# A change to a kernel

A Trainium2 kernel in raw Bass. Each change is traced through the code before it is run; then its result is given, and at the end why.

## The inputs

From the reference program:

~~~python
D_MODEL = 2048
BATCH = 1
SEQ = 256
DEPTH = 2
N_MIXERS = 3
EPS = 1e-6
M_HEADS = 8
M_DV = D_MODEL // M_HEADS
M_DQK = M_DV // 2
M_CHUNK = 64
F_BIAS_INIT = 3.0
A_HEADS = 16
A_DHEAD = D_MODEL // A_HEADS
IDX_HEADS = 16
IDX_DIM = 64
TOPK_MAX = 256
Q_BLOCK = 128
CONV_WIDTH = 31
D_FF = 5632
FFN_CONV_WIDTH = 3
kernel_name = "hybrid_mlstm_dsa_conformer_convffn"
_drawn_inputs = setup_inputs
def setup_inputs(seed: int = 0) -> dict:
    key = jax.random.key(seed)
    ks = jax.random.split(key, 24)
    D = D_MODEL
    na, nb_, nc = n_layers_of(0), n_layers_of(1), n_layers_of(2)
    out_scale = (2 * DEPTH) ** -0.5
    def nrm(k, shape, scale):
        return jax.random.normal(k, shape, jnp.float32) * scale
    pa = 2 * M_HEADS * M_DQK + 2 * M_HEADS * M_DV + 2 * M_HEADS
    pb = A_HEADS * A_DHEAD + 2 * A_DHEAD + IDX_HEADS * IDX_DIM + IDX_DIM + IDX_HEADS
    gate_b = jnp.concatenate([nrm(ks[3], (na, M_HEADS), 0.1),
                              F_BIAS_INIT + nrm(ks[4], (na, M_HEADS), 0.1)], axis=-1)
    return {
        'x': nrm(ks[0], (BATCH, SEQ, D), 1.0),
        'mix_norm_g': 1.0 + nrm(ks[1], (DEPTH, D), 0.02),
        'ffn_norm_g': 1.0 + nrm(ks[2], (DEPTH, D), 0.02),
        'mlstm_w_in': nrm(ks[5], (na, D, pa), D ** -0.5),
        'mlstm_gate_b': gate_b,
        'mlstm_head_g': 1.0 + nrm(ks[6], (na, M_HEADS * M_DV), 0.02),
        'mlstm_w_out': nrm(ks[7], (na, M_HEADS * M_DV, D), (M_HEADS * M_DV) ** -0.5 * out_scale),
        'dsa_w_in': nrm(ks[8], (nb_, D, pb), D ** -0.5),
        'dsa_q_g': 1.0 + nrm(ks[9], (nb_, A_DHEAD), 0.02),
        'dsa_k_g': 1.0 + nrm(ks[10], (nb_, A_DHEAD), 0.02),
        'dsa_w_out': nrm(ks[11], (nb_, A_HEADS * A_DHEAD, D), (A_HEADS * A_DHEAD) ** -0.5 * out_scale),
        'conv_w_in': nrm(ks[12], (nc, D, 2 * D), D ** -0.5),
        'conv_dw_w': nrm(ks[13], (nc, CONV_WIDTH, D), CONV_WIDTH ** -0.5),
        'conv_dw_b': nrm(ks[14], (nc, D), 0.02),
        'conv_ln_g': 1.0 + nrm(ks[15], (nc, D), 0.02),
        'conv_ln_b': nrm(ks[16], (nc, D), 0.02),
        'conv_w_out': nrm(ks[17], (nc, D, D), D ** -0.5 * out_scale),
        'ffn_w_up': nrm(ks[18], (DEPTH, D, 2 * D_FF), D ** -0.5),
        'ffn_dw_w': nrm(ks[19], (DEPTH, FFN_CONV_WIDTH, 2 * D_FF), FFN_CONV_WIDTH ** -0.5),
        'ffn_w_down': nrm(ks[20], (DEPTH, D_FF, D), D_FF ** -0.5 * out_scale),
    }
def setup_inputs(seed=0):
    import zlib
    import numpy as np
    out = dict(_drawn_inputs(seed))
    spreads = {}
    factors = {'mix_norm_g': 3.073,
     'ffn_norm_g': 4.041,
     'mlstm_head_g': 6.163,
     'dsa_q_g': 8.0,
     'dsa_k_g': 8.0}
    for name, (base, spread) in spreads.items():
        noise = np.random.default_rng([zlib.crc32(name.encode()), seed]).standard_normal(out[name].shape)
        drawn = base * np.exp(spread * noise) if base else spread * noise
        out[name] = __import__('jax').numpy.asarray(drawn.astype(out[name].dtype))
    for name, factor in factors.items():
        out[name] = (out[name] * factor).astype(out[name].dtype)
    return out
~~~

## The kernel

This version passes the check below. Parts that the changes do not touch are left out, as marked.

~~~python
from contextlib import ExitStack
import numpy as np
import concourse.bass as bass
from concourse import mybir
F32 = mybir.dt.float32
F32R = mybir.dt.float32r
ALU = mybir.AluOpType
ACT = mybir.ActivationFunctionType
AX = mybir.AxisListType
P = 128
T = 256
D = 2048
KT = D // P
EPS = 1e-6
M_HEADS, DK, DV = 8, 128, 256
A_HEADS, DH = 16, 128
# ... lines 17 to 24 left out
BLK = 8
LEAD = 3
RING = 4
H_MLSTM = 0
H_WOUT0 = H_MLSTM + 12 * M_HEADS
H_FFN0 = H_WOUT0 + 2 * KT
H_DSA_QI = H_FFN0 + 24 * GROUPS
H_DSA_KV = H_DSA_QI + 16
H_DSA_Q = H_DSA_KV + 4
H_WOUT1 = H_DSA_Q + 2 * A_HEADS
# ... lines 35 to 37 left out
D_WOUT0 = D_MLSTM + 3 * M_HEADS
D_FFN0 = D_WOUT0 + KT // 2
D_DSA_QI = D_FFN0 + 8 * GROUPS
D_DSA_KV = D_DSA_QI + 4
D_DSA_Q = D_DSA_KV + 1
D_WOUT1 = D_DSA_Q + A_HEADS // 2
# ... lines 44 to 47 left out
C_DSA_KV = C_DSA_QI + 4
C_DSA_Q = C_DSA_KV + 1
C_FFN1 = C_DSA_Q + A_HEADS // 2
M_K, M_V, M_O, M_GATE = M_HEADS * DK, 2 * M_HEADS * DK, 2 * M_HEADS * DK + M_HEADS * DV, 2 * M_HEADS * (DK + DV)
# ... lines 52 to 57 stand in the diff
    with ctx:
        def sb(name, shape, dt=F32):
            return ctx.enter_context(nc.sbuf_tensor(name, shape, dt))
        def sem(name):
            return ctx.enter_context(nc.semaphore(name))
# ... lines 63 to 65 left out
        X = sb("X", [P, KT, T])
        xs = sb("xs", [P, KT, 2, T], F32R)
        mix = sb("mix", [P, KT, 2, T], F32R)
        hid = sb("hid", [P, GROUP, 2, T], F32R)
        rms_scale = sb("rms_scale", [P, T])
        ident = sb("ident", [P, P])
        ones = sb("ones", [P, T])
        neg_future = sb("neg_future", [P, T])
        mask_q = sb("mask_q", [P, 3 * P])
# ... lines 75 to 82 stand in the diff
        sq = sb("sq", [P, 4, T])
        sq_sum = sb("sq_sum", [P, 4, T])
        scratch = sb("scratch", [P, 7400])
        def part(at, *shape, rows=P):
            n = int(np.prod(shape))
            v = scratch[0:rows, at:at + n]
            if len(shape) == 2:
                v = v.rearrange("p (a b) -> p a b", a=shape[0])
            return v
# ... lines 92 to 101 left out
        E = part(3328, 3 * P)
# ... lines 103 to 110 stand in the diff
        gates = part(6160, T, rows=40)
        gA = part(6416, T, rows=M_HEADS)
# ... lines 113 to 117 left out
        QI = part(1280, 8, T)
# ... lines 119 to 125 left out
        KV = part(5168, 2, T)
        KN = part(5680, T)
# ... lines 128 to 140 stand in the diff
        CB = part(512, 2, T)
# ... lines 142 to 146 left out
        ps = ctx.enter_context(nc.psum_tensor("ps", [P, 8, 512], F32))
# ... lines 148 to 150 left out
        halves_used = sem("halves_used")
        psum_free = sem("psum_free")
        tails = sem("tails")
        chain = sem("chain")
# ... lines 155 to 167 left out
        squares = sem("squares")
# ... lines 169 to 177 stand in the diff
        side_tail = sem("side_tail")
# ... lines 179 to 194 left out
        s_ready = sem("s_ready")
# ... lines 196 to 204 stand in the diff
        kw_ready = sem("kw_ready")
# ... lines 206 to 210 left out
        relu_used = sem("relu_used")
# ... lines 212 to 227 stand in the diff
        exp_ready = sem("exp_ready")
# ... lines 229 to 231 left out
        pt_ready = sem("pt_ready")
# ... lines 233 to 246 left out
        w_out = [mlstm_w_out[0].rearrange("(k p) n -> p k n", p=P), dsa_w_out[0].rearrange("(k p) n -> p k n", p=P)]
# ... lines 248 to 250 left out
        def _(sp):
            def load(base, per, i, c, src, cols):
# ... lines 253 to 255 left out
                if first >= RING:
                    sp.wait_ge(halves_split, 2 * (number - RING) + 2)
                dst = raw[:, first % RING].rearrange("p (k n) -> p k n", n=cols)
                sp.dma_start(dst, src).then_inc(load_done[first % RING], 16)
# ... lines 260 to 265 stand in the diff
                pair(base, per, i, c + 2, w_in0, M_V + h * DV)
                pair(base, per, i, c + 4, w_in0, M_O + h * DV)
# ... lines 268 to 281 left out
            with sp.Fori(0, 3) as i:
                head(6, 12, i, 0, 2 * i + 1)
# ... lines 284 to 291 stand in the diff
                pair(H_DSA_QI // 2, 4, i, 2, w_in1, A_QI + i * 4 * P + 2 * P)
            pair(H_DSA_KV // 2, 4, 0, 0, w_in1, A_KV)
            with sp.Fori(0, 4) as i:
# ... lines 295 to 302 stand in the diff
                sp.dma_start(out[0, b * P:(b + 1) * P, :], x_tok[:, b]).then_inc(stored, 16)
# ... lines 304 to 328 left out
        def dve_split(dve, n, off):
            if n >= H_END:
                return
            dve.wait_ge(halves_hi, n + 1 + off)
            dve.tensor_tensor(split_half(w_lo, n), raw_half(n), split_half(w_hi, n).bitcast(F32), ALU.subtract).then_inc(halves_split, 1)
        @block.tensor
        def _(pe):
# ... lines 336 to 346 left out
            def half(n, off, j, bank, mv):
                pe.wait_ge(halves_split, n + 1 + off)
                for b in range(BLK):
                    k = BLK * j + b
                    mm = hi_lo(bank, w_hi[:, n % RING, b], w_lo[:, n % RING, b], mv[:, k], k == 0, k == KT - 1)
                mm.then_inc(halves_used, 1)
            def pair(n, off, d, doff, mv, before=(None,) * 4, wait_mv=None):
                bank = 2 * (d % 2)
                if d >= 2:
                    pe.wait_ge(psum_free, d - 1 + doff)
                for c in range(4):
                    if before[c]:
                        before[c]()
                    if wait_mv:
# ... lines 361 to 371 stand in the diff
                        pe.wait_ge(xs_ready, 4 * i + (2 if c == 0 else 4))
                return w
# ... lines 374 to 408 left out
            def head_values(h):
                pe.wait_ge(s_ready, h + 1)
                for j in range(2):
                    causal(6, j * T, V[:, 0, j * P:(j + 1) * P], V[:, 1, j * P:(j + 1) * P], S)
# ... lines 413 to 420 stand in the diff
                    for j in range(2):
                        mm = pe.transpose(ps[:, 4, s * DV + j * P:s * DV + (j + 1) * P],
                                          vT[:, j, s * P:(s + 1) * P], ident[:])
                mm.then_inc(v_turned, 1)
            def head(n, off, d, doff, h, prev):
                a = [None] * 12
                if prev is not None:
# ... lines 428 to 433 stand in the diff
            def turn_a():
                pe.wait_ge(a_ready, 1)
                for b in range(2):
# ... lines 437 to 462 stand in the diff
                        pe.wait_ge(xs_ready, 4 * norm + 2)
# ... lines 464 to 473 stand in the diff
                            half(n0 + 4 * q + c, off, c // 2, 2 * q + c % 2, xs)
                    for q in range(2):
                        for kk in range(2):
                            if q == 0:
                                pe.wait_ge(hid_ready, done + 2 * g + kk + 1)
                            for u in range(2):
# ... lines 480 to 488 left out
                                (mm if mm is not None else None).then_inc(halves_used, 1)
                group(n0, 0, d0, 0, 0, True)
                with pe.Fori(1, GROUPS) as g:
# ... lines 492 to 498 stand in the diff
                    mm = hi_lo(4, side_w_hi[:, k], side_w_lo[:, k], xs[:, k], k == 0, k == KT - 1)
                mm.then_inc(side_mm, 1)
# ... lines 501 to 506 left out
            def scores(t):
# ... lines 508 to 512 left out
                for b in range(2):
                    w = (b + 1) * P
                    for s in range(2):
                        mm = pe.matmul(ps[:, 4 + 2 * b + s, 0:w], QI[64 * s:64 * s + 64, t, b * P:(b + 1) * P],
                                       KI[64 * s:64 * s + 64, 0:w], start=True, stop=True)
                    mm.then_inc(score_mm, 1)
# ... lines 519 to 538 stand in the diff
                for a in range(2):
                    pe.matmul(ps[:, 5 + a, 0:P], QN[:, a, 0:P], KN[:, 0:P], start=True, stop=True)
                    mm = pe.matmul(ps[:, 5 + a, P:3 * P], QN[:, a, P:T], KN[:], start=True, stop=True)
                mm.then_inc(logit_mm, 1)
            def turn_probs(p):
                pe.wait_ge(probs_ready, p + 1)
                for a, bank in ((0, 7), (1, 5)):
                    for c in range(3):
                        mm = pe.transpose(ps[:, bank, c * P:(c + 1) * P], LM[:, a, c * P:(c + 1) * P], ident[:])
                mm.then_inc(probs_turned, 1)
            def values(p):
                pe.wait_ge(pt_ready, p + 1)
                pe.wait_ge(va_ready, 1)
                for a in range(2):
# ... lines 553 to 571 stand in the diff
                for r in range(4):
                    bank = 4 * b + r
                    for k in range(4):
                        mm = pe.transpose(ps[:, bank, k * P:(k + 1) * P], X[:, 4 * r + k, b * P:(b + 1) * P], ident[:])
                    mm.then_inc(y_turned, 1)
        @block.scalar
        def _(act):
# ... lines 579 to 612 left out
            def og_neg_exp(h):
                act.wait_ge(og_ready, h + 1)
                act.activation(HG[:], og[:], ACT.Exp, scale=-1.0).then_inc(og_exp, 1)
            def head_weights(h):
                act.wait_ge(qk_mm, h + 1)
                act.activation(em[:], ps[:, 4, T:2 * T], ACT.Copy).then_inc(em_ready, 1)
                act.wait_ge(e_ready, h + 1)
                act.activation(E[:], E[:], ACT.Exp).then_inc(w_ready, 1)
            def head_squares(h):
                act.wait_ge(h_ready, h + 1)
                act.activation(sq[:, 0:2], H[:], ACT.Square).then_inc(h_sq, 1)
            def head_hi(h):
                act.wait_ge(hg_ready, h + 1)
                act.activation(mix[:, bass.ds(2 * h, 2), 0], HG[:], ACT.Copy).then_inc(mix_hi, 1)
# ... lines 627 to 629 left out
            def head(n, off, c, coff, h, prev):
                bank0 = c % 2
                for k in range(12):
                    act_split(act, n + k + LEAD, off)
                    if prev is not None:
# ... lines 635 to 638 left out
                        if k == 3:
                            head_squares(prev)
# ... lines 641 to 647 stand in the diff
# ... lines 648 to 651 left out
# ... lines 652 to 665 stand in the diff
                    act.wait_ge(up_ready, count + 1)
# ... lines 667 to 749 left out
            def pt_copy(p):
                act.wait_ge(probs_turned, p + 1)
                act.activation(PT[:, 0], ps[:, 7, 0:3 * P], ACT.Copy)
                act.activation(PT[:, 1], ps[:, 5, 0:3 * P], ACT.Copy).then_inc(pt_ready, 1)
            def av_hi(p):
# ... lines 755 to 771 stand in the diff
            for k in range(4):
# ... lines 773 to 775 left out
# ... lines 776 to 787 stand in the diff
# ... lines 788 to 791 left out
            def link(ins):
                own.n += 1
                ins.then_inc(chain, 1)
                dve.wait_ge(chain, own.n + own.off)
# ... lines 796 to 811 left out
            def norm(i, g0):
                for r in range(4):
                    dve.wait_ge(xs_hi, 4 * i + r + 1)
                    for k in range(4 * r, 4 * r + 4):
                        ins = dve.scalar_tensor_tensor(xs[:, k, 1], X[:, k], vecs[:, g0 + k:g0 + k + 1],
# ... lines 817 to 821 left out
                    else:
                        ins = dve.tensor_tensor(sq_sum[:], sq_sum[:], sq[:], ALU.add)
                    ins.then_inc(squares_used, 1)
# ... lines 825 to 833 stand in the diff
            dve.tensor_copy(vecs[:], ps[:, 0, 0:V_ROWS])
# ... lines 835 to 845 left out
# ... lines 846 to 855 stand in the diff
            link(dve.tensor_copy(gF[:], gates[32:40]))
# ... lines 857 to 867 left out
            def head_rows_pick(h):
                if not isinstance(h, int) or h > 0:
                    dve.wait_ge(qk_mm, h)
                dve.tensor_scalar(head_rows[:], rows_m[:], ident[0:M_HEADS, bass.ds(h, 1)], None,
                                  ALU.mult).then_inc(rows_ready, 1)
            def head_exponent(h):
                dve.wait_ge(em_ready, h + 1)
                dve.scalar_tensor_tensor(E[:, 0:T], ps[:, 4, 0:T], a_tok[:, 0, bass.ds(h, 1)], neg_future[:],
                                         ALU.add, ALU.add)
                dve.scalar_tensor_tensor(E[:, T:T + P], ps[:, 4, P:T], a_tok[:, 1, bass.ds(h, 1)],
                                         neg_future[:, 0:P], ALU.add, ALU.add).then_inc(e_ready, 1)
            def head_s(h):
                dve.wait_ge(w_ready, h + 1)
                dve.scalar_tensor_tensor(S[:], ps[:, 5, 0:3 * P], float(DK ** -0.5), E[:], ALU.mult,
                                         ALU.mult).then_inc(s_ready, 1)
            def head_o(h):
                dve.wait_ge(og_exp, h + 1)
                link(dve.tensor_scalar(og[:], HG[:], 1.0, None, ALU.add))
                link(dve.reciprocal(og[:], og[:]))
            def head_h(h):
# ... lines 888 to 890 left out
                link(dve.reciprocal(den[:], den[:]))
# ... lines 892 to 908 stand in the diff
                dve.tensor_tensor(mix[:, bass.ds(2 * h, 2), 1], HG[:], mix[:, bass.ds(2 * h, 2), 0].bitcast(F32),
                                  ALU.subtract).then_inc(mix_ready, 1)
            def head(n, off, c, coff, h, prev):
                for k in range(12):
                    dve_split(dve, n + k + LEAD, off)
                    if prev is not None:
# ... lines 915 to 918 left out
                        if k == 2:
                            head_s(prev)
                            head_o(prev)
# ... lines 922 to 936 stand in the diff
                    if prev is None and k == 9:
# ... lines 938 to 945 left out
# ... lines 946 to 976 stand in the diff
                        for j in range(2):
                            ins = dve.scalar_tensor_tensor(dst[:, j], pads[:, j, tap:tap + T],
                                                           taps[:, l, tap, bass.ds(tile0 + j, 1)], dst[:, j],
                                                           ALU.mult, ALU.add)
                            if tap == 0 and j == 1 and signal is not None:
                                ins.then_inc(signal, 1)
# ... lines 983 to 1030 left out
            def accumulate(t):
                for b in range(2):
# ... lines 1033 to 1035 left out
                    for s in range(2):
# ... lines 1037 to 1040 left out
                        else:
                            ins = dve.scalar_tensor_tensor(sc, r, wi, sc, ALU.mult, ALU.add)
# ... lines 1043 to 1053 left out
            for j in range(5):
# ... lines 1055 to 1060 stand in the diff
                        dve.wait_ge(wi_ready, 1)
                    if j and k in (2, 3):
# ... lines 1063 to 1092 stand in the diff
                                       score[:].rearrange("p (a t) -> p a t", a=1).broadcast_to([P, 2, 3 * P]), ALU.add))
# ... lines 1094 to 1096 left out
                dve.tensor_scalar(mx[:], mx[:], -1.0, None, ALU.mult).then_inc(max_ready, 1)
            def inverse(p):
                dve.wait_ge(exp_ready, p + 1)
                dve.reciprocal(sums[:], sums[:]).then_inc(inv_ready, 1)
            def av_lo(p):
                dve.wait_ge(mix_hi, M_HEADS + p + 1)
                dve.tensor_tensor(mix[:, bass.ds(2 * p, 2), 1], ps[:, 7].rearrange("p (a t) -> p a t", a=2),
# ... lines 1104 to 1140 stand in the diff
                    dve.wait_ge(y_turned, 4 * b + r + 1)
                    dve.tensor_copy(x_tok[:, b, 512 * r:512 * (r + 1)], ps[:, 4 * b + r]).then_inc(y_copied, 1)
        @block.gpsimd
        def _(pool):
# ... lines 1145 to 1163 left out
            for c in (0, 2 * P):
# ... lines 1165 to 1184 stand in the diff
    import concourse.bacc as bacc
# ... lines 1186 to 1196 left out
~~~

## The check

Each version is built for the chip and then run in the instruction-level simulator with its race detector on. The run must end, and the outputs must be finite and agree with the reference within bounds. A version can fail by a data race, a semaphore race, a deadlock, NaN or inf, wrong values, a read of memory that it has not written, or a refusal by the build. The simulator fills memory that was never written with NaN and refuses most reads of bytes that still belong to an earlier tile.

## Change 1, to the kernel above

~~~diff
--- before.py
+++ after.py
@@ -52,6 +52,10 @@
 A_KV, A_QI = A_HEADS * DH, A_HEADS * DH + 2 * DH
 A_KW = A_QI + I_HEADS * I_DIM
 V_MIXG, V_FFNG, V_HEADG, V_QG, V_KG, V_ROWS = 0, 2 * KT, 4 * KT, 5 * KT, 5 * KT + 1, 5 * KT + 2
+ROOT_HEADS = 1
+ROOT_X = (0, 1 + M_HEADS, 2 + M_HEADS, 4 + M_HEADS + A_HEADS // 2)
+ROOT_K = 3 + M_HEADS
+ROOT_Q = 4 + M_HEADS
 def trunk(nc, x, mix_norm_g, ffn_norm_g, mlstm_w_in, mlstm_gate_b, mlstm_head_g, mlstm_w_out,
           dsa_w_in, dsa_q_g, dsa_k_g, dsa_w_out, ffn_w_up, ffn_dw_w, ffn_w_down, out):
     ctx = ExitStack()
@@ -75,8 +79,10 @@
         vecs = sb("vecs", [P, V_ROWS])
         taps = sb("taps", [P, 2, TAPS, UP_TILES])
         gate_b = sb("gate_b", [40, 1])
-        power = sb("power", [P, 2 * T])
-        var_x = sb("var_x", [P, T])
+        power = sb("power", [P, 4])
+        mean_sq = sb("mean_sq", [P, 4])
+        root = sb("root", [P, 4])
+        diag = sb("diag", [P, 4, P])
         tail = sb("tail", [P, 2, T])
         both = sb("both", [P, 2, T])
         pads = sb("pads", [P, 2, T + TAPS - 1])
@@ -103,8 +109,6 @@
         S = part(3712, 3 * P)
         den = part(4096, T)
         H = part(4352, 2, T)
-        var = part(4864, T)
-        rh = part(5120, T)
         HG = part(5376, 2, T)
         a_tok = part(5888, 2, M_HEADS)
         gate_raw = part(5904, KT, 16)
@@ -128,13 +132,9 @@
         VA = part(5936, 2, DH)
         qg = part(6192, 1)
         QT = part(0, 2, T)
-        var_k = part(1024, T)
         QN = part(512, 2, T)
-        var2 = part(1280, 2, T)
-        rq = part(1792, 2, T)
         LM = part(2304, 2, 3 * P)
         PT = part(6200, 2, 3 * P)
-        rk = part(6968, T)
         mx = part(3072, 2, 2)
         sums = part(3076, 2, 2)
         CA = part(0, 2, T)
@@ -169,9 +169,11 @@
         squares_used = sem("squares_used")
         xs_ready = sem("xs_ready")
         sq_ready = sem("sq_ready")
-        sq_mm = sem("sq_mm")
-        var_ready = sem("var_ready")
-        scale_ready = sem("scale_ready")
+        sums_mm = sem("sums_mm")
+        mean_ready = sem("mean_ready")
+        root_ready = sem("root_ready")
+        diag_ready = sem("diag_ready")
+        spread_mm = sem("spread_mm")
         side_hi = sem("side_hi")
         side_split = sem("side_split")
         side_mm = sem("side_mm")
@@ -196,9 +198,6 @@
         pv_mm = sem("pv_mm")
         h_ready = sem("h_ready")
         h_sq = sem("h_sq")
-        h_mm = sem("h_mm")
-        h_var = sem("h_var")
-        h_scale = sem("h_scale")
         hg_ready = sem("hg_ready")
         mix_hi = sem("mix_hi")
         mix_ready = sem("mix_ready")
@@ -212,16 +211,11 @@
         kv_ready = sem("kv_ready")
         kv_sq = sem("kv_sq")
         kv_mm = sem("kv_mm")
-        kv_var = sem("kv_var")
-        kv_scale = sem("kv_scale")
         va_ready = sem("va_ready")
         kn_ready = sem("kn_ready")
         qg_ready = sem("qg_ready")
         q_ready = sem("q_ready")
         q_sq = sem("q_sq")
-        q_mm = sem("q_mm")
-        q_var = sem("q_var")
-        q_scale = sem("q_scale")
         qn_ready = sem("qn_ready")
         logit_mm = sem("logit_mm")
         max_ready = sem("max_ready")
@@ -260,6 +254,10 @@
             def pair(base, per, i, c, w, col):
                 for hf in range(2):
                     load(base, per, i, c + hf, w[:, BLK * hf:BLK * hf + BLK, bass.ds(col, 2 * P)], 2 * P)
+            def two_pairs(base, i, w):
+                for hf in range(2):
+                    for q in range(2):
+                        load(base, 4, i, 2 * hf + q, w[:, BLK * hf:BLK * hf + BLK, bass.ds((2 * i + q) * 2 * P, 2 * P)], 2 * P)
             def head(base, per, i, c, h):
                 load(base, per, i, c, w_in0[:, :, bass.ds(h * DK, DK)], DK)
                 load(base, per, i, c + 1, w_in0[:, :, bass.ds(M_K + h * DK, DK)], DK)
@@ -284,8 +282,7 @@
                 head(6, 12, i, 6, 2 * i + 2)
             head(42, 12, 0, 0, 7)
             with sp.Fori(0, 4) as i:
-                pair(H_WOUT0 // 2, 4, i, 0, w_out[0], i * 4 * P)
-                pair(H_WOUT0 // 2, 4, i, 2, w_out[0], i * 4 * P + 2 * P)
+                two_pairs(H_WOUT0 // 2, i, w_out[0])
             ffn(H_FFN0 // 2, 0)
             with sp.Fori(0, 2) as i:
                 pair(H_DSA_QI // 2, 4, i, 0, w_in1, A_QI + i * 4 * P)
@@ -295,8 +292,7 @@
                 pair(H_DSA_Q // 2, 4, i, 0, w_in1, i * 4 * P)
                 pair(H_DSA_Q // 2, 4, i, 2, w_in1, i * 4 * P + 2 * P)
             with sp.Fori(0, 4) as i:
-                pair(H_WOUT1 // 2, 4, i, 0, w_out[1], i * 4 * P)
-                pair(H_WOUT1 // 2, 4, i, 2, w_out[1], i * 4 * P + 2 * P)
+                two_pairs(H_WOUT1 // 2, i, w_out[1])
             ffn(H_FFN1 // 2, 1)
             for b in range(2):
                 sp.wait_ge(y_copied, 4 * (b + 1))
@@ -361,11 +357,23 @@
                         wait_mv(c)
                     unit, j = (c // 2, c % 2) if layout(n) == UNIT else (c % 2, c // 2)
                     half(n + c, off, j, bank + unit, mv)
+            def sums(bank, at, columns):
+                for c, tiles in enumerate(columns):
+                    for j, t in enumerate(tiles):
+                        mm = pe.matmul(ps[:, bank, at + c:at + c + 1], t, ones[:, 0:1], start=j == 0,
+                                       stop=j == len(tiles) - 1)
+                mm.then_inc(sums_mm, 1)
+            def spread(bank, at, n, number):
+                pe.wait_ge(diag_ready, number + 1)
+                pe.matmul(ps[:, bank, at:at + n * P], ones[:, 0:P], diag[:, 0:n].rearrange("p a t -> p (a t)"),
+                          start=True, stop=True).then_inc(spread_mm, 1)
             def norm_sum(i):
                 pe.wait_ge(sq_ready, i + 1)
                 if i in (1, 3):
                     pe.wait_ge(psum_free, D_FFN0 if i == 1 else D_FFN1)
-                pe.matmul(ps[:, 7, 0:T], ones[:, 0:P], sq_sum[:, 0], start=True, stop=True).then_inc(sq_mm, 1)
+                sums(7, 0, [[sq_sum[:, 0, 0:P]], [sq_sum[:, 0, P:T]]])
+            def norm_spread(i):
+                spread(7, 0, 2, ROOT_X[i])
             def xs_wait(i):
                 def w(c):
                     if c in (0, 2):
@@ -413,8 +421,7 @@
                 causal(7, 0, ones[:, 0:P], ones[:, 0:P], S).then_inc(pv_mm, 1)
             def head_square(h):
                 pe.wait_ge(h_sq, h + 1)
-                pe.matmul(ps[:, 7, T:2 * T], ones[:, 0:P], sq[:, 0], start=True, stop=False)
-                pe.matmul(ps[:, 7, T:2 * T], ones[:, 0:P], sq[:, 1], start=False, stop=True).then_inc(h_mm, 1)
+                sums(7, T, [[sq[:, j, b * P:(b + 1) * P] for j in range(2)] for b in range(2)])
             def head_turn_v(h):
                 pe.wait_ge(vT_ready, h + 1)
                 for s in range(2):
@@ -428,6 +435,7 @@
                     a[1] = lambda: head_scores(prev)
                     a[3] = lambda: head_values(prev)
                     a[5] = lambda: head_square(prev)
+                    a[7] = lambda: spread(7, T, 2, ROOT_HEADS + prev)
                 a[10] = lambda: head_turn_v(h)
                 for c in range(3):
                     pair(n + 4 * c, off, d + c, doff, xs, a[4 * c:4 * c + 4])
@@ -437,26 +445,29 @@
                     mm = pe.transpose(ps[:, 5, b * M_HEADS:(b + 1) * M_HEADS], gA[:, b * P:(b + 1) * P],
                                       ident[0:M_HEADS, 0:M_HEADS])
                 mm.then_inc(a_turned, 1)
-            pair(0, 0, 0, 0, xs, (lambda: norm_sum(0), None, None, None))
+            pair(0, 0, 0, 0, xs, (lambda: norm_sum(0), lambda: norm_spread(0), None, None))
             pair(4, 0, 1, 0, xs)
             pair(8, 0, 2, 0, xs, (None, turn_a, lambda: head_turn_v(0), None))
             with pe.Fori(0, 3) as i:
                 head(12, 24 * i, 3, 6 * i, 2 * i + 1, 2 * i)
                 head(24, 24 * i, 6, 6 * i, 2 * i + 2, 2 * i + 1)
             head(84, 0, 21, 0, 7, 6)
-            def out_proj(n, d, last, ready, first_before):
-                def w(c):
-                    if c == 2:
-                        pe.wait_ge(mix_ready, last)
-                    if c == 0:
-                        pe.wait_ge(mix_ready, ready)
-                pair(n, 0, d, 0, mix, first_before, wait_mv=w)
-                pair(n + 4, 0, d + 1, 0, mix)
+            def out_proj(n, d, steps):
+                def two_pairs(n, off, d, doff, steps):
+                    for c in range(8):
+                        if c in (0, 2):
+                            pe.wait_ge(psum_free, d + c // 2 - 1 + doff)
+                        for f in steps.get(c, ()):
+                            f()
+                        half(n + c, off, c // 4, 2 * (c % 4 // 2) + c % 2, mix)
+                two_pairs(n, 0, d, 0, steps)
                 with pe.Fori(0, 3) as i:
-                    pair(n + 8, 8 * i, d + 2, 2 * i, mix)
-                    pair(n + 12, 8 * i, d + 3, 2 * i, mix)
-            out_proj(H_WOUT0, D_WOUT0, M_HEADS, M_HEADS // 2,
-                     (lambda: head_scores(7), lambda: head_values(7), lambda: head_square(7), None))
+                    two_pairs(n + 8, 8 * i, d + 2, 2 * i, {})
+            def mixed(count):
+                return lambda: pe.wait_ge(mix_ready, count)
+            out_proj(H_WOUT0, D_WOUT0, {
+                0: (lambda: head_scores(7), mixed(M_HEADS // 2)), 1: (lambda: head_values(7),),
+                2: (lambda: head_square(7),), 4: (lambda: spread(7, T, 2, ROOT_HEADS + 7), mixed(M_HEADS))})
             def ffn(n0, d0, norm, done):
                 def first(c):
                     if c == 0:
@@ -464,10 +475,11 @@
                     if c == 1:
                         norm_sum(norm)
                     if c == 2:
+                        norm_spread(norm)
                         pe.wait_ge(xs_ready, 4 * norm + 4)
                 def group(n0, off, d0, doff, g, peel):
                     for q in range(4):
-                        pe.wait_ge(psum_free, d0 - (1 if q == 0 else 0) + doff)
+                        pe.wait_ge(psum_free, d0 + (-1, 0, 0, 1)[q] + doff)
                         for c in range(4):
                             if peel and q == 0:
                                 first(c)
@@ -492,7 +504,6 @@
                     group(n0 + 24, 24 * g - 24, d0 + 8, 8 * g - 8, g, False)
             ffn(H_FFN0, D_FFN0, 1, 0)
             def kw_unit():
-                norm_sum(2)
                 pe.wait_ge(side_split, 2)
                 pe.wait_ge(psum_free, D_DSA_QI)
                 for k in range(KT):
@@ -519,20 +530,22 @@
             for j in range(4):
                 t = 2 * (j - 1)
                 if j == 0:
-                    pair(H_DSA_QI, 0, D_DSA_QI, 0, xs, wait_mv=xs_wait(2))
+                    pair(H_DSA_QI, 0, D_DSA_QI, 0, xs, (None, lambda: norm_sum(2), None, lambda: norm_spread(2)), wait_mv=xs_wait(2))
                     kw_unit()
                 else:
                     pair(H_DSA_QI + 4 * j, 0, D_DSA_QI + j, 0, xs,
                          (None, (lambda: turn_wi()) if j == 1 else None, lambda t=t: scores(t), lambda t=t: scores(t + 1)))
             def kv_sum():
                 pe.wait_ge(kv_sq, 1)
-                pe.matmul(ps[:, 4, 0:T], ones[:, 0:P], sq[:, 0], start=True, stop=True)
+                sums(4, 0, [[sq[:, 0, b * P:(b + 1) * P]] for b in range(2)])
                 for s in range(2):
                     mm = pe.transpose(ps[:, 4, T + s * P:T + (s + 1) * P], KV[:, 1, s * P:(s + 1) * P], ident[:])
                 mm.then_inc(kv_mm, 1)
             def q_sum(p):
                 pe.wait_ge(q_sq, p + 1)
-                pe.matmul(ps[:, 4], ones[:, 0:P], sq[:, 0:2].rearrange("p a t -> p (a t)"), start=True, stop=True).then_inc(q_mm, 1)
+                sums(4, 0, [[sq[:, a, b * P:(b + 1) * P]] for a in range(2) for b in range(2)])
+            def q_spread(p):
+                spread(4, 0, 4, ROOT_Q + p)
             def logits(p):
                 pe.wait_ge(qn_ready, p + 1)
                 pe.wait_ge(kn_ready, 1)
@@ -553,19 +566,18 @@
                     mm = causal(7, a * T, VA[:, 0], VA[:, 1], PT[:, a])
                 mm.then_inc(av_mm, 1)
             pair(H_DSA_KV, 0, D_DSA_KV, 0, xs, (None, None, lambda: scores(6), lambda: scores(7)))
-            pair(H_DSA_Q, 0, D_DSA_Q, 0, xs, (None, lambda: kv_sum(), None, None))
-            pair(H_DSA_Q + 4, 0, D_DSA_Q + 1, 0, xs, (None, lambda: q_sum(0), None, lambda: logits(0)))
+            pair(H_DSA_Q, 0, D_DSA_Q, 0, xs, (None, kv_sum, None, lambda: spread(4, 0, 2, ROOT_K)))
+            pair(H_DSA_Q + 4, 0, D_DSA_Q + 1, 0, xs, (None, lambda: q_sum(0), None, lambda: q_spread(0)))
             def q_frame(n, off, d, doff, p):
-                def b1():
-                    q_sum(p - 1)
-                    turn_probs(p - 2)
-                pair(n, off, d, doff, xs, (None, b1, lambda: values(p - 2), lambda: (pe.wait_ge(pt_ready, p - 1), logits(p - 1))))
+                pair(n, off, d, doff, xs, (lambda: logits(p - 2), lambda: q_sum(p - 1), lambda: turn_probs(p - 2),
+                                           lambda: (values(p - 2), q_spread(p - 1))))
             with pe.Fori(0, 3) as i:
                 q_frame(H_DSA_Q + 8, 8 * i, D_DSA_Q + 2, 2 * i, 2 * i + 2)
                 q_frame(H_DSA_Q + 12, 8 * i, D_DSA_Q + 3, 2 * i, 2 * i + 3)
-            out_proj(H_WOUT1, D_WOUT1, M_HEADS + 8, M_HEADS + 4,
-                     (lambda: (q_sum(7), turn_probs(6)), lambda: (values(6), logits(7)),
-                      lambda: (turn_probs(7), values(7)), None))
+            out_proj(H_WOUT1, D_WOUT1, {
+                0: (lambda: logits(6), lambda: q_sum(7), mixed(M_HEADS + 4)), 1: (lambda: turn_probs(6),),
+                2: (lambda: values(6), lambda: q_spread(7)), 3: (lambda: logits(7),),
+                4: (lambda: turn_probs(7), lambda: values(7), mixed(M_HEADS + 8))})
             ffn(H_FFN1, D_FFN1, 3, 2 * GROUPS)
             pe.wait_ge(psum_free, D_FFN1 + 8 * GROUPS)
             for b in range(2):
@@ -641,7 +653,7 @@
                     if k % 4 == 3:
                         j = k // 4
                         tail_copy(n + k, off, c + j, c + j, coff, coff, 2 * ((c + j) % 2))
-                    if prev is not None and k == 6:
+                    if prev is not None and k == 8:
                         head_hi(prev)
                     if k == 10:
                         head_v(h)
@@ -652,14 +664,14 @@
             head(84, 0, 21, 0, 7, 6)
             def out_proj(n, pre):
                 for k in range(8):
+                    act_split(act, n + k + LEAD, 0)
                     for f in pre.get(k, ()):
                         f()
-                    act_split(act, n + k + LEAD, 0)
                 with act.Fori(0, 3) as i:
                     for k in range(8):
                         act_split(act, n + 8 + k + LEAD, 8 * i)
-            out_proj(H_WOUT0, {0: (lambda: og_neg_exp(7), lambda: head_weights(7), lambda: head_squares(7),
-                                   lambda: head_hi(7))})
+            out_proj(H_WOUT0, {0: (lambda: og_neg_exp(7), lambda: head_weights(7)), 1: (lambda: head_squares(7),),
+                               3: (lambda: head_hi(7),)})
             def ffn(n0, d0, c0, l, done, norm_i, last):
                 norm(norm_i, V_FFNG + KT * l, psum_free, d0)
                 def tap2(dst, tile0, count):
@@ -755,17 +767,11 @@
                 act.wait_ge(av_mm, p + 1)
                 act.activation(mix[:, bass.ds(2 * p, 2), 0], ps[:, 7].rearrange("p (a t) -> p a t", a=2),
                                ACT.Copy).then_inc(mix_hi, 1)
-            def q_frame(n, off, d, c, doff, p, one, two):
+            def q_frame(n, off, d, c, doff, p, two):
                 for k in range(4):
-                    if two and k == 0:
-                        probs(p - 2)
                     act_split(act, n + k + LEAD, off)
-                    if two and k == 1:
-                        pt_copy(p - 2)
-                    if two and k == 2:
-                        av_hi(p - 2)
-                    if one and k == 3:
-                        exps(p - 1)
+                    if two:
+                        (exps, probs, pt_copy, av_hi)[k](p - 2)
                     if k == 3:
                         tail_copy(n + 3, off, d, c, doff, doff, 2 * (d % 2))
                         q_squares(p)
@@ -776,12 +782,12 @@
                 if k == 3:
                     tail_copy(H_DSA_Q + 3, 0, D_DSA_Q, C_DSA_Q, 0, 0, 2 * (D_DSA_Q % 2))
                     q_squares(0)
-            q_frame(H_DSA_Q + 4, 0, D_DSA_Q + 1, C_DSA_Q + 1, 0, 1, True, False)
+            q_frame(H_DSA_Q + 4, 0, D_DSA_Q + 1, C_DSA_Q + 1, 0, 1, False)
             with act.Fori(0, 3) as i:
-                q_frame(H_DSA_Q + 8, 8 * i, D_DSA_Q + 2, C_DSA_Q + 2, 2 * i, 2 * i + 2, True, True)
-                q_frame(H_DSA_Q + 12, 8 * i, D_DSA_Q + 3, C_DSA_Q + 3, 2 * i, 2 * i + 3, True, True)
-            out_proj(H_WOUT1, {0: (lambda: probs(6), lambda: pt_copy(6), lambda: av_hi(6), lambda: exps(7),
-                                   lambda: probs(7), lambda: pt_copy(7), lambda: av_hi(7))})
+                q_frame(H_DSA_Q + 8, 8 * i, D_DSA_Q + 2, C_DSA_Q + 2, 2 * i, 2 * i + 2, True)
+                q_frame(H_DSA_Q + 12, 8 * i, D_DSA_Q + 3, C_DSA_Q + 3, 2 * i, 2 * i + 3, True)
+            out_proj(H_WOUT1, {0: (lambda: exps(6), lambda: probs(6)), 1: (lambda: pt_copy(6), lambda: av_hi(6)),
+                               2: (lambda: exps(7), lambda: probs(7)), 3: (lambda: pt_copy(7), lambda: av_hi(7))})
             ffn(H_FFN1, D_FFN1, C_FFN1, 1, 2 * GROUPS, 3, True)
         @block.vector
         def _(dve):
@@ -825,9 +831,20 @@
                     dve.wait_ge(squares_used, 4 * i + r + 1)
                 link(dve.tensor_tensor(sq_sum[:, 0:2], sq_sum[:, 0:2], sq_sum[:, 2:4], ALU.add))
                 dve.tensor_tensor(sq_sum[:, 0], sq_sum[:, 0], sq_sum[:, 1], ALU.add).then_inc(sq_ready, 1)
-            def norm_var(i):
-                dve.wait_ge(sq_mm, i + 1)
-                dve.tensor_scalar(var_x[:], ps[:, 7, 0:T], 1.0 / D, EPS, ALU.mult, ALU.add).then_inc(var_ready, 1)
+            def mean(src, n, count, number):
+                dve.wait_ge(sums_mm, number + 1)
+                dve.tensor_scalar(mean_sq[:, 0:n], src, 1.0 / count, EPS, ALU.mult, ALU.add).then_inc(mean_ready, 1)
+            def diagonal(n, number):
+                dve.wait_ge(root_ready, number + 1)
+                dve.tensor_tensor(diag[:, 0:n], ident[:].rearrange("p (a t) -> p a t", a=1).broadcast_to([P, n, P]),
+                                  root[:, 0:n].rearrange("p (a t) -> p a t", t=1).broadcast_to([P, n, P]),
+                                  ALU.mult).then_inc(diag_ready, 1)
+            def norm_root(i):
+                mean(ps[:, 7, 0:2], 2, D, ROOT_X[i])
+                diagonal(2, ROOT_X[i])
+            def norm_scale(i):
+                dve.wait_ge(spread_mm, ROOT_X[i] + 1)
+                link(dve.tensor_copy(rms_scale[:], ps[:, 7, 0:T]))
             for n in range(LEAD):
                 dve_split(dve, n, 0)
             dve.wait_ge(vecs_turned, 1)
@@ -846,10 +863,10 @@
             dve.tensor_tensor(side_w_lo[:, :, 32:40], gate_raw[:, :, 8:16], side_w_hi[:, :, 32:40].bitcast(F32),
                               ALU.subtract).then_inc(side_split, 1)
             norm(0, V_MIXG)
-            norm_var(0)
+            norm_root(0)
+            norm_scale(0)
             dve.wait_ge(side_tail, 1)
             link(dve.tensor_tensor(gates[:], ps[0:40, 4, 0:T], gate_tail, ALU.add))
-            dve.wait_ge(scale_ready, 1)
             link(dve.tensor_tensor(gates[:], gates[:], rms_scale[0:40], ALU.mult))
             link(dve.tensor_scalar(gates[:], gates[:], gate_b[:, 0:1], None, ALU.add))
             link(dve.tensor_scalar(gA[:], gates[32:40], -1.0, None, ALU.mult))
@@ -892,17 +909,18 @@
                 dve.tensor_tensor(H[:], ps[:, 6].rearrange("p (a t) -> p a t", a=2),
                                   den[:].rearrange("p (a t) -> p a t", a=1).broadcast_to([P, 2, T]),
                                   ALU.mult).then_inc(h_ready, 1)
-            def head_var(h):
-                dve.wait_ge(h_mm, h + 1)
-                dve.tensor_scalar(var[:], ps[:, 7, T:2 * T], 1.0 / DV, EPS, ALU.mult, ALU.add).then_inc(h_var, 1)
+            def head_mean(h):
+                mean(ps[:, 7, T:T + 2], 2, DV, ROOT_HEADS + h)
             def head_gate(h):
                 dve.wait_ge(h_ready, h + 1)
                 for j in range(2):
                     g = vecs[:, bass.ds(V_HEADG + 2 * h + j, 1)]
                     ins = dve.scalar_tensor_tensor(HG[:, j], H[:, j], g, og[:, j], ALU.mult, ALU.mult)
                 link(ins)
-                dve.wait_ge(h_scale, h + 1)
-                dve.tensor_tensor(HG[:], HG[:], rh[:].rearrange("p (a t) -> p a t", a=1).broadcast_to([P, 2, T]),
+                diagonal(2, ROOT_HEADS + h)
+            def head_scale(h):
+                dve.wait_ge(spread_mm, ROOT_HEADS + h + 1)
+                dve.tensor_tensor(HG[:], HG[:], ps[:, 7, T:2 * T].rearrange("p (a t) -> p a t", a=1).broadcast_to([P, 2, T]),
                                   ALU.mult).then_inc(hg_ready, 1)
             def head_lo(h):
                 dve.wait_ge(mix_hi, h + 1)
@@ -922,15 +940,15 @@
                         if k == 3:
                             head_h(prev)
                         if k == 5:
-                            head_var(prev)
+                            head_mean(prev)
                         if k == 6:
                             head_gate(prev)
                         if k == 7:
+                            head_scale(prev)
+                        if k == 8:
                             head_lo(prev)
                     if k % 4 == 3:
                         j = k // 4
-                        if prev is None and j == 0:
-                            dve.wait_ge(scale_ready, 1)
                         drain(c + j, coff, 2 * ((c + j) % 2))
                         ins = scaled((QK, vT, og)[j], c + j + 1 + coff)
                         ins.then_inc((qk_ready, vT_ready, og_ready)[j], 1)
@@ -946,31 +964,36 @@
             def out_proj(n, d, pre):
                 def one(nn, off, dd, doff, tile):
                     b = 2 * (dd % 2)
-                    dve.wait_ge(halves_used, nn + 4 + off)
+                    dve.wait_ge(halves_used, nn + 1 + off)
                     xt = X[:, bass.ds(tile, 2)]
                     link(dve.tensor_tensor(xt, ps[:, b:b + 2, 0:T], xt, ALU.add))
                     ins = dve.tensor_tensor(xt, ps[:, b:b + 2, T:2 * T], xt, ALU.add)
                     ins.then_inc(psum_free, 1)
                 for j in range(2):
                     for k in range(4):
+                        dve_split(dve, n + 4 * j + k + LEAD, 0)
                         for f in pre.get(4 * j + k, ()):
                             f()
-                        dve_split(dve, n + 4 * j + k + LEAD, 0)
-                    one(n + 4 * j, 0, d + j, 0, 2 * j)
+                        if 4 * j + k == 5:
+                            one(n + 5, 0, d, 0, 0)
+                one(n + 7, 0, d + 1, 0, 2)
                 def body(i):
                     for j in range(2):
                         for k in range(4):
                             dve_split(dve, n + 8 + 4 * j + k + LEAD, 8 * i)
-                        one(n + 8 + 4 * j, 8 * i, d + 2 + j, 2 * i, 4 + 4 * i + 2 * j)
+                            if 4 * j + k == 5:
+                                one(n + 13, 8 * i, d + 2, 2 * i, 4 + 4 * i)
+                    one(n + 15, 8 * i, d + 3, 2 * i, 6 + 4 * i)
                 loop(3, 2, body)
-            out_proj(H_WOUT0, D_WOUT0, {0: (lambda: head_rows_pick(7), lambda: head_exponent(7), lambda: head_s(7),
-                                            lambda: head_o(7), lambda: head_h(7), lambda: head_var(7),
-                                            lambda: head_gate(7), lambda: head_lo(7))})
+            out_proj(H_WOUT0, D_WOUT0, {
+                0: (lambda: head_rows_pick(7), lambda: head_exponent(7), lambda: head_s(7), lambda: head_o(7)),
+                1: (lambda: head_h(7),), 2: (lambda: head_mean(7), lambda: head_gate(7)),
+                3: (lambda: head_scale(7), lambda: head_lo(7))})
             def ffn(n0, d0, c0, l, done, norm_i, last):
                 dve.wait_ge(psum_free, d0)
                 norm(norm_i, V_FFNG + KT * l)
-                norm_var(norm_i)
-                dve.wait_ge(scale_ready, norm_i + 1)
+                norm_root(norm_i)
+                norm_scale(norm_i)
                 def conv(dst, tile0, count, signal):
                     dve.wait_ge(tap2_ready, count + 1)
                     for tap in (1, 0):
@@ -1055,6 +1078,8 @@
                 n = H_DSA_QI + 4 * j
                 for k in range(4):
                     dve_split(dve, n + k + LEAD, 0)
+                    if j == 0 and k == 1:
+                        norm_root(2)
                     if j == 1 and k == 0:
                         kw_drain()
                     if j == 1 and k == 1:
@@ -1063,30 +1088,30 @@
                         accumulate(2 * (j - 1) + k - 2)
                     if k == 3:
                         if j == 0:
-                            norm_var(2)
-                            dve.wait_ge(scale_ready, 3)
+                            norm_scale(2)
                         drain(C_DSA_QI + j, 0, 2 * (j % 2))
                         ins = scaled(QI[:, 2 * j:2 * j + 2] if j < 4 else KV, D_DSA_QI + j + 1)
                         ins.then_inc(qi_ready if j < 4 else kv_ready, 1)
             link(dve.tensor_tensor(score[:], score[:], mask_q[:], ALU.add))
-            def kv_norm():
+            def k_root():
                 dve.wait_ge(va_ready, 1)
-                dve.tensor_scalar(var_k[:], ps[:, 4, 0:T], 1.0 / DH, EPS, ALU.mult, ALU.add).then_inc(kv_var, 1)
-                dve.wait_ge(kv_scale, 1)
+                mean(ps[:, 4, 0:2], 2, DH, ROOT_K)
+                diagonal(2, ROOT_K)
+            def k_norm():
+                dve.wait_ge(spread_mm, ROOT_K + 1)
                 dve.wait_ge(kv_ready, 1)
-                dve.scalar_tensor_tensor(KN[:], KV[:, 0], vecs[:, V_KG:V_KG + 1], rk[:], ALU.mult,
+                dve.scalar_tensor_tensor(KN[:], KV[:, 0], vecs[:, V_KG:V_KG + 1], ps[:, 4, 0:T], ALU.mult,
                                          ALU.mult).then_inc(kn_ready, 1)
             def select_mask():
                 link(dve.tensor_scalar(work[:], work[:], 2 * NEG, NEG, ALU.is_gt, ALU.mult))
                 link(dve.tensor_tensor(score[:], work[:], mask_q[:], ALU.add))
-            def q_var_(p):
-                dve.wait_ge(q_mm, p + 1)
-                dve.tensor_scalar(var2[:], ps[:, 4].rearrange("p (a t) -> p a t", a=2), 1.0 / DH, EPS, ALU.mult,
-                                  ALU.add).then_inc(q_var, 1)
+            def q_mean(p):
+                mean(ps[:, 4, 0:4], 4, DH, ROOT_Q + p)
             def q_norm(p):
-                dve.wait_ge(q_scale, p + 1)
+                dve.wait_ge(spread_mm, ROOT_Q + p + 1)
                 dve.wait_ge(qg_ready, 1)
-                dve.scalar_tensor_tensor(QN[:], QT[:], qg[:, 0:1], rq[:], ALU.mult, ALU.mult).then_inc(qn_ready, 1)
+                dve.scalar_tensor_tensor(QN[:], QT[:], qg[:, 0:1], ps[:, 4].rearrange("p (a t) -> p a t", a=2),
+                                         ALU.mult, ALU.mult).then_inc(qn_ready, 1)
             def softmax_in(p):
                 dve.wait_ge(logit_mm, p + 1)
                 link(dve.tensor_tensor(LM[:], ps[:, 5:7, 0:3 * P],
@@ -1104,37 +1129,41 @@
                                   mix[:, bass.ds(2 * p, 2), 0].bitcast(F32), ALU.subtract).then_inc(mix_ready, 1)
             def q_frame(n, off, d, c, doff, p, one, two, extra=None):
                 for k in range(4):
+                    dve_split(dve, n + k + LEAD, off)
                     if two and k == 0:
+                        softmax_in(p - 2)
+                    if two and k == 1:
                         inverse(p - 2)
-                    dve_split(dve, n + k + LEAD, off)
+                    if one and k == 1:
+                        q_mean(p - 1)
+                    if one and k == 2:
+                        diagonal(4, ROOT_Q + p - 1)
                     if extra:
                         extra(k)
-                    if one and k == 1:
-                        q_var_(p - 1)
-                    if one and k == 2:
-                        q_norm(p - 1)
-                    if two and k == 2:
+                    if two and k == 3:
                         av_lo(p - 2)
                     if one and k == 3:
-                        softmax_in(p - 1)
+                        q_norm(p - 1)
                     if k == 3:
                         drain(c, doff, 2 * (d % 2))
                         scaled(QT[:], d + 1 + doff).then_inc(q_ready, 1)
             def frame0(k):
                 if k == 1:
-                    kv_norm()
-                topk_round(2 * k)
-                topk_round(2 * k + 1)
+                    k_root()
+                if k == 3:
+                    k_norm()
+                topk_round(k)
             q_frame(H_DSA_Q, 0, D_DSA_Q, C_DSA_Q, 0, 0, False, False, frame0)
+            q_frame(H_DSA_Q + 4, 0, D_DSA_Q + 1, C_DSA_Q + 1, 0, 1, True, False, lambda k: topk_round(4 + k))
             select_mask()
-            q_frame(H_DSA_Q + 4, 0, D_DSA_Q + 1, C_DSA_Q + 1, 0, 1, True, False)
             def two_pairs(i):
                 q_frame(H_DSA_Q + 8, 8 * i, D_DSA_Q + 2, C_DSA_Q + 2, 2 * i, 2 * i + 2, True, True)
                 q_frame(H_DSA_Q + 12, 8 * i, D_DSA_Q + 3, C_DSA_Q + 3, 2 * i, 2 * i + 3, True, True)
             loop(3, 4, two_pairs)
-            out_proj(H_WOUT1, D_WOUT1, {0: (lambda: inverse(6), lambda: q_var_(7), lambda: q_norm(7),
-                                            lambda: av_lo(6), lambda: softmax_in(7), lambda: inverse(7),
-                                            lambda: av_lo(7))})
+            out_proj(H_WOUT1, D_WOUT1, {
+                0: (lambda: softmax_in(6), lambda: q_mean(7), lambda: inverse(6), lambda: diagonal(4, ROOT_Q + 7)),
+                1: (lambda: av_lo(6), lambda: q_norm(7)), 2: (lambda: softmax_in(7), lambda: inverse(7)),
+                3: (lambda: av_lo(7),)})
             ffn(H_FFN1, D_FFN1, C_FFN1, 1, 2 * GROUPS, 3, True)
             for b in range(2):
                 for r in range(4):
@@ -1165,20 +1194,19 @@
                 ins = pool.affine_select(out=mask_q[:, c:c + P], in_=mask_q[:, c:c + P], compare_op=ALU.is_ge, fill=NEG,
                                          base=0, pattern=[[-1, P]], channel_multiplier=1)
             ins.then_inc(consts, 1)
-            def inverse_root(dst, src, wait, count, signal):
-                pool.wait_ge(wait, count)
-                w = power[:, 0:T] if len(src.shape) == 2 else power[:].rearrange("p (a t) -> p a t", a=2)
-                pool.tensor_tensor(dst, src, w, ALU.pow).then_inc(signal, 1)
-            inverse_root(rms_scale[:], var_x[:], var_ready, 1, scale_ready)
+            def inverse_root(number, n):
+                pool.wait_ge(mean_ready, number + 1)
+                pool.tensor_tensor(root[:, 0:n], mean_sq[:, 0:n], power[:, 0:n], ALU.pow).then_inc(root_ready, 1)
+            inverse_root(ROOT_X[0], 2)
             with pool.Fori(0, M_HEADS) as h:
-                inverse_root(rh, var, h_var, h + 1, h_scale)
-            inverse_root(rms_scale[:], var_x[:], var_ready, 2, scale_ready)
+                inverse_root(ROOT_HEADS + h, 2)
+            inverse_root(ROOT_X[1], 2)
             pool.dma_start(kw_raw, w_in1[:, :, A_KW:A_KW + 80]).then_inc(kw_in, 16)
-            inverse_root(rms_scale[:], var_x[:], var_ready, 3, scale_ready)
-            inverse_root(rk, var_k, kv_var, 1, kv_scale)
+            inverse_root(ROOT_X[2], 2)
+            inverse_root(ROOT_K, 2)
             with pool.Fori(0, A_HEADS // 2) as p:
-                inverse_root(rq, var2, q_var, p + 1, q_scale)
-            inverse_root(rms_scale[:], var_x[:], var_ready, 4, scale_ready)
+                inverse_root(ROOT_Q + p, 4)
+            inverse_root(ROOT_X[3], 2)
 _INS = ["x", "mix_norm_g", "ffn_norm_g", "mlstm_w_in", "mlstm_gate_b", "mlstm_head_g", "mlstm_w_out", "dsa_w_in",
         "dsa_q_g", "dsa_k_g", "dsa_w_out", "ffn_w_up", "ffn_dw_w", "ffn_w_down"]
 def kernel(**inputs):
~~~

### Trace

1. Hunks in order.
- Constants: ROOT_HEADS = 1, ROOT_X = (0, 9, 10, 20), ROOT_K = 11, ROOT_Q = 12.
- Buffers: `power` shrinks to [P, 4]; `mean_sq`, `root`, `diag` are new; `var`, `rh`, `var_k`, `var2`, `rq`, `rk`, `var_x` go.
- Semaphores: `sums_mm`, `mean_ready`, `root_ready`, `diag_ready`, `spread_mm` replace the per-norm sets.
- sp: `two_pairs` loads both output pairs with the row half outermost.
- PE: `sums`, `spread`; banks 7 and 4; new `before` slots; `out_proj` on banks 0 to 3; the FFN wait for q = 3; `norm_sum(2)` moved; q frames shifted.
- ACT: `head_hi` at k = 8; q frames and `out_proj` regrouped.
- DVE: `mean`, `diagonal`, `norm_root`, `norm_scale`, head, k and q versions; `out_proj` drains at halves n+5 and n+7; topk spread over two frames.
- Pool: `inverse_root(number, n)` on [P, n].

2. Is the numbering dense? X0 = 0, heads 1..8, X1 = 9, X2 = 10, K = 11, Q = 12..19, X3 = 20. Pool runs X0, 8 heads, X1, X2, K, 8 Q, X3: the same order. Each stage increments once per number, so every `number + 1` wait matches.

3. Are `mean_sq`, `root` and `diag` rewritten too early? DVE waits `root_ready` before the next `mean`, so Pool has read `mean_sq`. Pool writes `root` only after the next `mean_ready`, behind the earlier `diagonal` on DVE. Each use waits `spread_mm` before the next `diagonal`. These reuses close.

4. Is the arithmetic right? `sums` uses 128 tokens as stationary columns and `ones[:, 0:1]` as moving operand, giving one mean square per token partition. `spread` sums `diag` over partitions, so column a*128+t holds root[t, a] on every partition. For q, column 2a+b lands at token 128b+t of head a. Successive `start` flags in one bank clear only bits of finished columns; the Trainium skill's PSUM page says that data stays.

5. First head frame with a predecessor: PE squares at c = 5 and spreads at c = 7. DVE does mean at k = 5, gate and diagonal at k = 6, scale at k = 7. The k = 7 split of half n+10 needs half n+6, issued before the spread. ACT `head_hi` at k = 8 waits `hg_ready` from DVE k = 7, and DVE `head_lo` follows it. A middle frame is the same with +24 halves; the last is `head(84, 0, 21, 0, 7, 6)`. No cycle.

6. Bank 7: DVE reads T:2T in `head_scale`; the next PE write there is `head_values` of the next head, which waits `s_ready`, later on DVE. For the FFN, q = 3 uses banks 6 and 7 and waits d0+1, the count after the first FFN drain, hence after `norm_scale` on DVE. The exact drain placement is left out. In DSA, `norm_sum(2)` at c = 1 waits `sq_ready` 3 and the spread at c = 3 waits the diagonal made at DVE k = 1; neither needs a later half.

7. `kv_sum` raises `sums_mm` before its transposes into bank 4. Can DVE read bank 4 during them? `k_root` first waits `va_ready`; its producer is left out, though the name and `kv_mm` point to the VA copy after the transposes. No finding rests on it.

8. Q frames, p = 2: logits(0) at c = 0, softmax at DVE k = 0, exps at ACT k = 0, inverse at DVE k = 1, probs at ACT k = 1, turn at c = 2, copy at ACT k = 2, values and spread at c = 3, `av_lo` and `q_norm` at DVE k = 3. Each wait is met by an earlier slot. Bank 5 is rewritten by the next logits after `values` waited `pt_ready`.

9. Load order in `two_pairs`: halves 0,1 are rows 0..7 of pair 0, halves 2,3 of pair 1, halves 4,5 rows 8..15 of pair 0, halves 6,7 of pair 1. PE uses `c // 4` as row half and bank `2 * (c % 4 // 2) + c % 2`: pair 0 always in banks 0,1, pair 1 in banks 2,3. This matches the loads.

10. Does DVE read the same banks? `one` keeps `b = 2 * (dd % 2)`. The parity of d therefore matters, while the new PE code does not use d for the bank. The MLSTM units are 0..23 (`head(84, 0, 21, ...)` ends at 23), so D_MLSTM = 0 and D_WOUT0 = 24. For the first call, dd = 24 gives banks 0,1 and dd = 25 gives banks 2,3. It agrees; the drain after half n+5 covers pair 0, the one after n+7 covers pair 1.

11. Second call. D_FFN0 = 24 + 8 = 32; D_DSA_QI = 32 + 8*GROUPS, even; D_DSA_KV = +4, even; `D_DSA_Q = D_DSA_KV + 1`, odd; `D_WOUT1 = D_DSA_Q + A_HEADS // 2` adds 8, odd. So `one(n + 5, 0, d, 0, 0)` has dd odd and reads `ps[:, 2:4]`, and `one(n + 7, 0, d + 1, 0, 2)` reads `ps[:, 0:2]`. PE still puts pair 0 in banks 0,1. The old `pair` took `bank = 2 * (d % 2)` on PE and so agreed.

12. Is the first mismatched read ordered with PE? `one` waits `halves_used` n+6, that is halves 0..5. Halves 6 and 7 then write banks 2 and 3. PE's half 6 waits `halves_split` n+7, met by DVE's split at k = 3, and half 7 waits n+8, met at k = 4; the drain comes after the k = 5 split. PE's `psum_free` waits in this round are at c = 0 and 2, and its step 4 waits concern probabilities and `mix`, not this drain. Nothing orders DVE's read of banks 2,3 against PE's writes of halves 6,7. The Trainium skill's PSUM page treats a TensorE write and a VectorE read of one bank and quadrant without a semaphore as a collision.

13. The reuse wait at c = 0, `psum_free >= d - 1`, also assumes banks 0,1 held unit d-2; for odd d it is unit d-1. On the first round `q_sum(7)` waits `q_sq`, behind that unit's drain, so that access closes. In later rounds `steps` is empty and PE can write banks 0,1 while unit d+1 is still being read there: a second race.

14. Values are wrong too: X tiles 0,1 would receive pair 1, partly accumulated, and tiles 2,3 pair 0. The comparison comes later than the unordered access.

15. Ranking: no earlier failure was found in the norms, the first projection or the q frames. In the second output projection the odd D_WOUT1 makes DVE read banks 2,3 while PE accumulates halves 6 and 7 there, with no ordering on any schedule. The forecast is a data race on PSUM, with swapped output pairs behind it.

Verdict before the run: it fails with a data race (chance of passing: 4 in 100).

### Result

The version failed with a data race.

~~~text
PsumBankConflict: PSUM bank conflict (core 0): DVE READ(ps) and the earlier PE WRITE(ps) both use PSUM bank 2, partitions 0-31, and nothing orders them: the earlier instruction is PE instruction #7693 and engine DVE is only synchronized with PE instructions through #7689.
Prior Instruction I-4148 :  PE Matmult out=[dt.float32@ps_set+1024:[[4096, 128], [1, 512]]] in=[dt.float32r@mix_set+4608:[[8192, 128], [1, 512]], dt.float32r@w_hi_set+2176:[[4096, 128], [1, 128]]] start_tensor_calc=False stop_tensor_calc=False tile_size=(128, 128) tile_position=(0, 0) 
Current Instruction I-8342 : DVE TensorTensor wait:S[halves_used]>=450 out=[dt.float32@X_set:[[4096, 128], [1, 512]]] in=[dt.float32@ps_set+1024:[[4096, 128], [512, 2], [1, 256]], dt.float32@X_set:[[4096, 128], [1, 512]]] op=AluOpType.add  update:S[chain]++1
~~~

## Trying a fix

Steps 11 and 12 found it: `halves_used` >= 450 is DVE's drain with odd `dd`, reading bank 2; PE's write there has offsets of k = 9, ring slot 2, hence half n + 6. Banking PE by unit parity also closes step 13's reuse.

~~~diff
--- before.py
+++ after.py
@@ -460,5 +460,5 @@
                         for f in steps.get(c, ()):
                             f()
-                        half(n + c, off, c // 4, 2 * (c % 4 // 2) + c % 2, mix)
+                        half(n + c, off, c // 4, 2 * ((d + c % 4 // 2) % 2) + c % 2, mix)
                 two_pairs(n, 0, d, 0, steps)
                 with pe.Fori(0, 3) as i:
~~~

Both calls now match the DVE banks. For odd `d`, pair 0 takes banks 2 and 3, last held by unit d-2, and pair 1 takes banks 0 and 1 of unit d-1; the waits `d - 1` and `d` cover exactly these. The first call is unchanged. No count or space changes. The second FFN starts on banks 0 and 1, but its `xs_ready` wait likely follows every drain. A hidden fault in that unrun part is the remaining risk. Chance of passing: 89 in 100.

The patched version passed the check.

The pass bears out the cause and the forecast; the patched version was not run on a chip. The patch cures the fault: it adds no wait, restores the parity that `one` reads with, and keeps the row-half order and both drains. The later rounds' reuse closes by the same line, which no run tested alone. That the second FFN's `xs_ready` wait follows every drain leans on left-out lines of `norm`, as the forecast's "likely" admits.

## Why change 1 failed

Writer and reader must agree on the PSUM bank of each unit: `halves_used` counts halves and `psum_free` counts drained units, and neither names a bank. Before the change PE's `bank = 2 * (d % 2)` matched DVE's `b = 2 * (dd % 2)` for even and odd units alike.

A chip would be harmed: the Trainium skill's PSUM page says a TensorE write and a VectorE access on one bank and quadrant at once collide.

The trace in hindsight. The forecast made before the run of change 1 was right. Steps 10 to 12 decided it: D_WOUT1 is odd, and with GROUPS = 11, which follows from H_WOUT1 = 444, it is 133. Step 4 says mean square where `sums` gives only the sum of squares, which DVE's `mean` then divides. Step 7 rests on left-out lines, as it says; step 13's remark on `q_sq` rests on the unprinted body of `q_squares`, and step 10's D_MLSTM = 0 is inferred. Step 13's second race and step 14's swapped pairs, neither shown by a run, share the cause and are gone in the patched version. The pass settles the norms for the simulator only.

To carry over. When a change moves one side's PSUM bank choice off a unit counter, compute the bank on the writer and on the reader for every call, including one whose starting unit is odd; here the first call agreed and only the second did not.
